# A change to a kernel

A Trainium2 kernel in raw Bass for eight cores. Each change is traced through the code before it is run; then its result is given, and at the end why.

## The inputs

From the reference program:

~~~python
D_MODEL = 1024
BATCH = 1
SEQ = 1024
DEPTH = 2
CONV_WIDTH = 5
NORM_EPS = 1e-5
SSD_HEADS = 16
SSD_HEAD_DIM = 64
SSD_INNER = SSD_HEADS * SSD_HEAD_DIM
SSD_STATE = 128
SSD_GROUPS = 2
SSD_CHUNK = 128
SSD_CONV_CH = SSD_INNER + 2 * SSD_GROUPS * SSD_STATE
GDN_HEADS = 8
GDN_HEAD_DIM = 128
GDN_INNER = GDN_HEADS * GDN_HEAD_DIM
GDN_CHUNK = 64
GDN_CONV_CH = 3 * GDN_INNER
EVEN_SPLITS = (SSD_INNER, SSD_CONV_CH, 2 * SSD_HEADS, GDN_CONV_CH, GDN_INNER, 2 * GDN_HEADS, 2 * GDN_HEADS)
EVEN_IN_COLS = sum(EVEN_SPLITS)
EVEN_MIX_WIDTH = SSD_INNER + GDN_INNER
ATTN_HEADS = 16
ATTN_KV_HEADS = 4
ATTN_REP = ATTN_HEADS // ATTN_KV_HEADS
ATTN_HEAD_DIM = 64
ATTN_WINDOW = 128
ATTN_BLOCK = ATTN_WINDOW
ATTN_SPLITS = (ATTN_HEADS * ATTN_HEAD_DIM, ATTN_KV_HEADS * ATTN_HEAD_DIM, ATTN_KV_HEADS * ATTN_HEAD_DIM)
ATTN_IN_COLS = sum(ATTN_SPLITS)
D_FF = 4 * D_MODEL
N_EVEN = (DEPTH + 1) // 2
N_ODD = DEPTH // 2
DEEPNORM_ALPHA = (2 * DEPTH) ** 0.25
~~~

The reference program's inputs, by name, type and shape, before any split over the cores:

~~~text
x: float32 [1, 1024, 1024]
even_w_in: float32 [1, 1024, 6720]
ssd_conv_w: float32 [1, 5, 1536]
ssd_conv_b: float32 [1, 1536]
ssd_dt_bias: float32 [1, 2, 16]
ssd_a_log: float32 [1, 2, 16]
ssd_d: float32 [1, 16]
ssd_norm_w: float32 [1, 1024]
gdn_conv_w: float32 [1, 5, 3072]
gdn_dt_bias: float32 [1, 2, 8]
gdn_a_log: float32 [1, 2, 8]
gdn_norm_w: float32 [1, 128]
even_w_out: float32 [1, 2048, 1024]
attn_w_qkv: float32 [1, 1024, 1536]
attn_sink: float32 [1, 16]
attn_w_o: float32 [1, 1024, 1024]
ln_mix_g: float32 [2, 1024]
ln_mix_b: float32 [2, 1024]
mlp_w1: float32 [2, 1024, 4096]
mlp_w2: float32 [2, 4096, 1024]
ln_ffn_g: float32 [2, 1024]
ln_ffn_b: float32 [2, 1024]
~~~

## The kernel

This version passes the check below. Parts that the changes do not touch are left out, as marked.

~~~python
from contextlib import ExitStack
import concourse.bass as bass
import concourse.mybir as mybir
import numpy as np
F32 = mybir.dt.float32
F32R = mybir.dt.float32r
ALU = mybir.AluOpType
ACT = mybir.ActivationFunctionType
AX = mybir.AxisListType.X
CORES = 8
P = 128
S = 1024
D = 1024
NT = S // P
NW = 3
NO = NT - NW
WIN = NW * P
# ... lines 18 to 23 left out
SSD_H, SSD_HD, SSD_G, SSD_N = 16, 64, 2, 128
SSD_GH = SSD_H // SSD_G
GDN_H, GDN_D = 8, 128
# ... lines 27 to 102 left out
class Tile:
    def __init__(self, n, slab, half, name, col, turn):
# ... lines 105 to 115 left out
        self.turned = {"B": 0, "C": SSD_G}[name] + col // P if name in ("B", "C") else None
# ... lines 117 to 136 left out
def bc_tiles(mem):
    n, m = 2 * SSD_G * WIN, NT * SSD_G * SSD_N
    return (mem["w_kv"][:, 0:n].rearrange("p (a s) -> p a s", s=WIN),
            mem["w_kv"][:, n:n + m].rearrange("p (t g n) -> p t g n", t=NT, g=SSD_G))
def phase_in(nc, A, mem):
    ps, ident, flags = mem["ps"], mem["ident"], mem["flags"]
# ... lines 143 to 153 left out
    with ExitStack() as ctx:
# ... lines 155 to 236 left out
        with nc.Block() as block:
            @block.sync
            def _(sp):
# ... lines 240 to 272 left out
                sp.dma_start(bt.rearrange("p t g n -> p t (g n)"), scr[:, :, SCR["B"]:SCR["B"] + SSD_G * SSD_N]).then_inc(s_bc, 16)
# ... lines 274 to 279 left out
            def _(pe):
                def narrow_products():
                    pe.wait_ge(s_wl, split_count(NARROW_AT))
                    for c in (0, *range(NW, NT)):
# ... lines 284 to 287 left out
                        at = 0 if c == 0 else c * P
                        out = ps[0:n, 6 + at // HALF, at % HALF:at % HALF + w]
# ... lines 290 to 361 left out
            def _(act):
# ... lines 363 to 442 left out
                def rows_out(t):
                    q = t.m % 2
                    for i, (c0, c1) in enumerate(t.units):
# ... lines 446 to 454 left out
                        if t.squares:
                            head, at = t.col // P, 0 if t.name == "k" else NT
                            act.wait_ge(s_tok, n)
                            for c in range(c0, c1):
                                last = act.activation(junk[:, c % 4, :], ps[:, 6 + n % 2, (c - c0) * P:(c - c0 + 1) * P], ACT.Square,
                                                      accum_out=mem["ssq"][:, head, at + c:at + c + 1])
# ... lines 461 to 500 left out
            def _(dve):
# ... lines 502 to 520 left out
                def narrow_chain():
# ... lines 522 to 525 left out
                    for chunks, to, at in ((slice(0, NW), slice(0, DECAYS), slice(0, DECAYS)),
                                           (slice(NW, NT), slice(0, SSD_H), slice(0, SSD_H)),
                                           (slice(NW, NT), slice(H0, H0 + GDN_H), slice(SSD_H, DIR_H))):
                        done(dve.tensor_tensor(pre[:, chunks, to], nps[:, chunks, at], bias[:, chunks, to], ALU.add))
# ... lines 530 to 592 left out
GRAMS = ((0, 1), (2, 3), (4, 5, 6, 7))
GDN_KEEP = 6
def key_at(t):
    return 2 * t if t < NW else NW + t
def first_pair(mem, h):
    u, n = NT + NW, 2 * NW * P
    at = NW * SSD_H * SSD_HD
    pair = mem["xs"][:, at + h * u * P:at + (h + 1) * u * P]
    at += 2 * u * P
    queries = mem["xs"][:, at + h * n:at + (h + 1) * n]
    return (pair.rearrange("p (u i) -> p u i", i=P), queries.rearrange("p (d t i) -> p d t i", d=2, t=NW))
def load_kq(sp, A, out, h, done):
    kt = A["kt"][h * P:(h + 1) * P, :]
    both = out[:, 0:2 * NW, :].rearrange("p (t a) i -> p a t i", a=2)
# ... lines 607 to 609 left out
def phase_ssd(nc, A, mem):
    ps, flags, y = mem["ps"], mem["flags"], mem["mix"]
    W = SSD_H * SSD_HD
    GW = W // SSD_G
    QH = 4
    QS = SSD_H // QH
    UNITS = 2 * NW
    RB = 4
    with ExitStack() as ctx:
# ... lines 619 to 622 left out
        ahead = mem["ahead"]
        state = sb("state", [P, 2, W])
        faded = sb("faded", [P, 2, SSD_G, GW])
        wgt, fade = sb("wgt", [P, NO, SSD_H]), sb("fade", [P, NO, SSD_H])
        oxe = sb("oxe", [P, 2, SSD_H, SSD_HD])
        xdt, xde = sb("xdt", [P, 2, SSD_H, SSD_HD]), sb("xde", [P, 2, SSD_H, SSD_HD])
        am, ed, sc = (sb(n, [P, QS, QH, P]) for n in ("am", "ed", "sc"))
        cbm = sb("cbm", [P, 2, SSD_G, P])
        part = sb("part", [P, 2, SSD_G, GW])
        drow = sb("drow", [P, SSD_H])
        wrow = sb("wrow", [P, W])
        sq = sb("sq", [P, GW])
        ss, rstd = sb("ss", [P, NW * SSD_G]), sb("rstd", [P, NW * SSD_G])
        eps = sb("eps", [P, 1])
        fall = part[0:GDN_H, :, :, :].rearrange("p d g n -> p (d g n)")[:, 0:(NT + NW) * P]
        s_xo = [sem(f"xo{i}") for i in range(NO)]
        s_sums = sem("sums")
        s_fall = sem("fall")
        s_kept = sem("kept")
        s_x = sem("x")
        s_z = sem("z")
        s_eps = sem("eps")
        s_wgt = sem("wgt_done")
        s_oxe = sem("oxe_done")
        s_onew = sem("onew")
        s_last = sem("last_gate")
        s_ahead = [sem(f"ahead{h}") for h in range(2)]
        s_kq = [sem(f"kq{h}") for h in range(2)]
        s_kk = sem("kk")
        s_km = sem("km")
        s_own = sem("own")
        s_prv = sem("prv")
        s_relu = sem("relu")
        s_decay = sem("decay")
        s_take = sem("take")
        s_y0 = sem("y0")
        s_xdt = sem("xdt_done")
        s_xde = sem("xde_done")
        s_cb = sem("cb")
        s_cbm = sem("cbm_done")
        s_am = sem("am_done")
        s_seg = sem("seg")
        s_exp = sem("exp")
        s_sc = sem("sc_done")
        s_diag = sem("diag")
        s_off = sem("off")
        s_part = sem("part_done")
        s_both = sem("both")
        s_y = sem("y_done")
        s_fade = sem("fade")
        s_new = sem("new")
        s_state = sem("state_done")
        s_gate = sem("gate")
        s_sq = sem("sq_done")
        s_rt = sem("rt")
        s_rs = sem("rs")
        s_nrm = sem("nrm")
        scr = A["scr"].rearrange("(t p) n -> p t n", p=P)
        DONE = (1, 2, 0)
        def chunk(n):
            return n // 2 if n % 2 == 0 else NW - 1 - n // 2
        def by_head(a):
            return a.rearrange("p (h c) -> p h c", c=SSD_HD)
# ... lines 686 to 691 stand in the diff
            @block.sync
            def _(sp):
                for i in range(NO):
                    sp.dma_start(xs[:, NW + i, :], scr[:, NW + i, SCR["xs"]:SCR["xs"] + W]).then_inc(s_xo[i], 16)
                sp.dma_start(xs[:, 0:NW, :], scr[:, 0:NW, SCR["xs"]:SCR["xs"] + W]).then_inc(s_x, 16)
                sp.dma_start(drow[:, :], A["ssd_d"].partition_broadcast(P)).then_inc(s_x, 16)
                sp.dma_start(z[:, :, :], scr[:, 0:NW, SCR["z"]:SCR["z"] + W]).then_inc(s_z, 16)
                sp.dma_start(wrow[:, :], A["ssd_norm_w"].partition_broadcast(P)).then_inc(s_z, 16)
                sp.wait_ge(s_fall, 1)
                sp.dma_start(A["fall"], fall[:, :]).then_inc(s_kept, 16)
                sp.wait_ge(s_kept, 16)
                for h in range(2):
                    sp.dma_start(ahead[:, 2 + h].rearrange("p u i -> p (u i)"), A["fall"][h, :].partition_broadcast(P)
                                 ).then_inc(s_ahead[h], 16)
                for h in range(2):
                    load_kq(sp, A, ahead[:, h], h, s_kq[h])
            @block.gpsimd
            def _(pool):
                pool.memset(eps[:, :], EPS).then_inc(s_eps, 1)
                pool.wait_ge(s_wgt, 2 * NO + 1)
                for i in range(NO):
                    pool.wait_ge(s_xo[i], 16)
                    if i >= 2:
                        pool.wait_ge(s_onew, i - 1)
                    pool.tensor_tensor(oxe[:, i % 2], by_head(xs[:, NW + i, :]),
                                       wgt[:, i, :].unsqueeze(2).broadcast_to(WIDE), ALU.mult).then_inc(s_oxe, 1)
                pool.wait_ge(s_x, 32)
                def skip(t):
                    pool.tensor_tensor(by_head(y[:, t, 0:W]), by_head(xs[:, t, :]),
                                       drow[:, :].unsqueeze(2).broadcast_to(WIDE), ALU.mult).then_inc(s_y0, 1)
                for n in range(UNITS):
                    d, t, last = n % 2, chunk(n), n >= UNITS - 2
                    if n >= 2:
                        pool.wait_ge(s_diag, 4 * (n - 1))
                    pool.tensor_tensor(xdt[:, d], by_head(xs[:, t, :]), cols("step", t, d).unsqueeze(2).broadcast_to(WIDE),
                                       ALU.mult).then_inc(s_xdt, 1)
                    if n < NW:
                        skip(chunk(n))
                    if last:
                        continue
                    if n >= 2:
                        pool.wait_ge(s_new, 2 * (n - 1))
                    pool.wait_ge(s_xdt, n + 1)
                    pool.tensor_tensor(xde[:, d], xdt[:, d], cols("eout", t, d).unsqueeze(2).broadcast_to(WIDE),
                                       ALU.mult).then_inc(s_xde, 1)
                    for g in range(SSD_G):
                        if n < 2:
                            pool.wait_ge(s_take, 2 * NO)
                        else:
                            pool.wait_ge(s_state, 2 * (n - 2) + g + 1)
                        pool.tensor_tensor(by_head(faded[:, d, g, :]), by_head(state[:, d, g * GW:(g + 1) * GW]),
                                           cols("etot", t, d, g).unsqueeze(2).broadcast_to(GROUP), ALU.mult).then_inc(s_fade, 1)
                pool.memset(mem["xown"][:, :], 0.0).then_inc(s_own, 1)
                pool.wait_ge(s_z, 32)
                for t in DONE[:2]:
                    pool.wait_ge(s_y, (8, 10, 12)[DONE.index(t)])
                    pool.tensor_tensor(y[:, t, 0:W], y[:, t, 0:W], z[:, t, :], ALU.mult).then_inc(s_gate, 1)
            @block.tensor
            def _(pe):
                def outside(i):
                    pe.wait_ge(s_oxe, i + 1)
                    if i >= 2:
                        pe.wait_ge(s_take, 2 * (i - 1))
                    for g in range(SSD_G):
                        last = pe.matmul(ps[:, 6 - 2 * (i % 2) + g, :], bt[:, NW + i, g, :],
                                         oxe[:, i % 2].rearrange("p h c -> p (h c)")[:, g * GW:(g + 1) * GW],
                                         start=True, stop=True)
                    last.then_inc(s_onew, 1)
                def gram(n):
                    t = chunk(n)
                    if n >= 1:
                        pe.wait_ge(s_cbm, n)
                    for g in range(SSD_G):
                        last = pe.matmul(ps[:, 0, g * P:(g + 1) * P], bct[:, g, t * P:(t + 1) * P],
                                         bct[:, SSD_G + g, t * P:(t + 1) * P], start=True, stop=True)
                    last.then_inc(s_cb, 1)
                def seg(n, q):
                    Q = n * QS + q
                    pe.wait_ge(s_am, Q + 1)
                    if Q >= 2:
                        pe.wait_ge(s_exp, Q - 1)
                    pe.matmul(ps[:, 1 + q % 2, :], mem[PAST[n % 2]][:, :], am[:, q].rearrange("p h l -> p (h l)"),
                              start=True, stop=True).then_inc(s_seg, 1)
                def off(n, g):
                    d, t = n % 2, chunk(n)
                    if n < 2:
                        pe.wait_ge(s_take, 2 * NO)
                    else:
                        pe.wait_ge(s_state, 2 * (n - 2) + g + 1)
                    if n >= 1:
                        pe.wait_ge(s_part, 2 * (n - 1) + g + 1)
                    pe.matmul(ps[:, 5 + g, :], bct[:, SSD_G + g, t * P:(t + 1) * P], state[:, d, g * GW:(g + 1) * GW],
                              start=True, stop=True).then_inc(s_off, 1)
                def diag(n, q):
                    pe.wait_ge(s_sc, n * QS + q + 1)
                    pe.wait_ge(s_xdt, n + 1)
                    if n >= 1 and q % 2 == 0:
                        pe.wait_ge(s_both, 2 * (n - 1) + q // 2 + 1)
                    for k in range(QH):
                        h = q * QH + k
                        last = pe.matmul(ps[:, 3 + q // 2, (h % 8) * SSD_HD:(h % 8 + 1) * SSD_HD],
                                         sc[:, q, k, :], xdt[:, n % 2, h, :], start=True, stop=True)
                    last.then_inc(s_diag, 1)
                def new(n, g):
                    pe.wait_ge(s_xde, n + 1)
                    if g == 0 and n >= 2:
                        pe.wait_ge(s_state, 2 * n - 1)
                    if g == 1:
                        pe.wait_ge(s_part, 2 * n + 1)
                    pe.matmul(ps[:, 7 - 2 * g, :], bt[:, chunk(n), g, :],
                              xde[:, n % 2].rearrange("p h c -> p (h c)")[:, g * GW:(g + 1) * GW],
                              start=True, stop=True).then_inc(s_new, 1)
                def falls():
                    dec = mem["dec"]
                    for u in range(NT + NW):
                        d, t = (0, u) if u < NT else (1, u - NT)
                        c = H0 + d * GDN_H
                        pe.matmul(ps[0:GDN_H, 3 + u // 4, u % 4 * P:(u % 4 + 1) * P], dec[:, t, c:c + GDN_H], mem[WITHIN[d]][:, :],
                                  start=True, stop=True)
                    out = ps[:, 2, 0:2 * NT * GDN_H].rearrange("p (t c) -> p t c", c=2 * GDN_H)
                    for d, n in ((0, NT), (1, NW)):
                        c = H0 + d * GDN_H
                        last = pe.matmul(out[:, 0:n, d * GDN_H:(d + 1) * GDN_H], mem[WITHIN[d]][:, :], dec[:, 0:n, c:c + GDN_H],
# ... lines 815 to 829 stand in the diff
                gram(0)
                outside(0)
                seg(0, 0)
                pe.wait_ge(s_fall, 3)
                seg(0, 1)
                for i in range(1, NO):
                    outside(i)
                for n in range(UNITS):
                    last, fresh = n == UNITS - 1, n < UNITS - 2
                    if n >= 1 and n - 1 < UNITS - 2:
                        pe.wait_ge(s_state, 2 * n)
                    off(n, 0)
                    off(n, 1)
                    if not fresh:
# ... lines 844 to 855 stand in the diff
                    if not last:
                        seg(n + 1, 0)
                    if fresh:
                        new(n, 1)
                    else:
                        delta_gram(n % 2, 2)
# ... lines 862 to 867 stand in the diff
                    d, t = n % 2, chunk(n)
                    if n >= 1:
                        act.wait_ge(s_seg, (n - 1) * QS + q + 1)
                    for k in range(QH):
                        c = d * SSD_H + q * QH + k
                        last = act.activation(am[:, q, k, :], mem[WITHIN[d]][:, :], ACT.Copy, scale=mem["dec"][:, t, c:c + 1])
                    last.then_inc(s_am, 1)
                act.wait_ge(s_sums, 1)
                act.activation(fall[:, :], ps[0:GDN_H, 3:6, :].rearrange("p b i -> p (b i)")[:, 0:(NT + NW) * P], ACT.Copy
                               ).then_inc(s_fall, 1)
                at = ps[:, 2, 0:2 * NT * GDN_H].rearrange("p (t c) -> p t c", c=2 * GDN_H)
                for d, n in ((0, NT), (1, NW)):
                    c = slice(d * GDN_H, (d + 1) * GDN_H)
                    act.activation(mem["at"][:, 0:n, c], at[:, 0:n, c], ACT.Copy).then_inc(s_fall, 1)
                for q in range(QS):
                    masks(0, q)
                def decays(k):
                    for i in range(2 * k, min(2 * k + 2, 2 * (NT + NW))):
                        h, u = divmod(i, NT + NW)
                        t, c = (u, h) if u < NT else (u - NT, h + GDN_H)
                        if u == 0:
                            act.wait_ge(s_ahead[h], 16)
                        last = act.activation(ahead[:, 2 + h, u, :], ahead[:, 2 + h, u, :], ACT.Relu, scale=-1.0,
                                              bias=mem["at"][:, t, c:c + 1])
                        if u == NT + NW - 1:
                            last.then_inc(s_relu, 1)
                def decay_exps(h):
                    act.wait_ge(s_relu, h + 1)
                    act.activation(ahead[:, 2 + h], ahead[:, 2 + h], ACT.Exp, scale=-1.0).then_inc(s_decay, 1)
                for n in range(UNITS):
                    if n >= 3 and n - 3 < 2:
                        decay_exps(n - 3)
                    for q in range(QS):
                        Q = n * QS + q
                        act.wait_ge(s_seg, Q + 1)
                        if n >= 1:
                            act.wait_ge(s_sc, Q - QS + 1)
                        act.activation(ed[:, q].rearrange("p h l -> p (h l)"), ps[:, 1 + q % 2, :], ACT.Exp).then_inc(s_exp, 1)
                        if n < UNITS - 1:
                            masks(n + 1, q)
                        if n >= 1:
                            decays(QS * (n - 1) + q)
                for j, t in enumerate(DONE):
                    if j < NW - 1:
                        act.wait_ge(s_gate, j + 1)
                    act.wait_ge(s_eps, 1)
                    for g in range(SSD_G):
                        if j == NW - 1:
                            act.wait_ge(s_last, g + 1)
                        k = SSD_G * j + g
                        if k >= 1:
                            act.wait_ge(s_sq, k)
                        act.activation(sq[:, :], y[:, t, g * GW:(g + 1) * GW], ACT.Square, accum_out=ss[:, k:k + 1]
                                       ).then_inc(s_sq, 1)
                    k = SSD_G * j
                    act.wait_ge(s_sq, k + SSD_G)
                    act.activation(rstd[:, k:k + SSD_G], ss[:, k:k + SSD_G], ACT.Sqrt, bias=eps[:, 0:1], scale=1.0 / GW
                                   ).then_inc(s_rt, 1)
            @block.vector
            def _(dve):
                etot = mem["etot"][:, NW:, 0:SSD_H]
# ... lines 929 to 956 left out
                def outside(i):
                    new = ps[:, 6 - 2 * (i % 2):8 - 2 * (i % 2), :].rearrange("p g n -> p (g n)")
                    dve.wait_ge(s_onew, i + 1)
                    for d in range(2):
                        flag = flags[:, F_SIDE + d * NO + i:F_SIDE + d * NO + i + 1]
                        if i == 0:
                            dve.tensor_scalar(state[:, d, :], new, flag, None, ALU.mult).then_inc(s_take, 1)
                        else:
                            dve.wait_ge(s_take, 2 * (i - 1) + d + 1)
                            dve.scalar_tensor_tensor(out=state[:, d, :], in0=new, scalar=flag, in1=state[:, d, :], op0=ALU.mult,
                                                     op1=ALU.add).then_inc(s_take, 1)
                def masked(n):
                    d = n % 2
                    dve.wait_ge(s_cb, n + 1)
                    dve.tensor_tensor(cbm[:, d], ps[:, 0, 0:SSD_G * P].rearrange("p (g l) -> p g l", g=SSD_G),
                                      mem[WITHIN[d]][:, :].unsqueeze(1).broadcast_to([P, SSD_G, P]), ALU.mult).then_inc(s_cbm, 1)
                def score(n, q):
                    Q = n * QS + q
                    dve.wait_ge(s_exp, Q + 1)
                    if n >= 1:
                        dve.wait_ge(s_diag, Q - QS + 1)
                    dve.wait_ge(s_cbm, n + 1)
                    dve.tensor_tensor(sc[:, q], ed[:, q], cbm[:, n % 2, q // 2, :].unsqueeze(1).broadcast_to([P, QH, P]),
                                      ALU.mult).then_inc(s_sc, 1)
                def from_state(n, g):
                    d, t = n % 2, chunk(n)
                    dve.wait_ge(s_off, 2 * n + g + 1)
                    dve.tensor_tensor(by_head(part[:, d, g, :]), by_head(ps[:, 5 + g, :]),
                                      cols("ein", t, d, g).unsqueeze(2).broadcast_to(GROUP), ALU.mult).then_inc(s_part, 1)
                def to_y(n, g):
                    d, t = n % 2, chunk(n)
                    dve.wait_ge(s_part, 2 * n + g + 1)
                    dve.wait_ge(s_diag, n * QS + 2 * g + 2)
                    dve.tensor_tensor(part[:, d, g, :], ps[:, 3 + g, :], part[:, d, g, :], ALU.add).then_inc(s_both, 1)
                    dve.wait_ge(s_both, 2 * n + g + 1)
                    out = y[:, t, g * GW:(g + 1) * GW]
                    if n < NW:
                        dve.wait_ge(s_y0, n + 1)
                    if n >= NW:
                        dve.wait_ge(s_y, 2 * (UNITS - 1 - n) + g + 1)
                    dve.tensor_tensor(out, out, part[:, d, g, :], ALU.add).then_inc(s_y, 1)
                def to_state(n, g):
                    d = n % 2
                    dve.wait_ge(s_fade, 2 * n + g + 1)
                    dve.wait_ge(s_new, 2 * n + g + 1)
                    dve.tensor_tensor(state[:, d, g * GW:(g + 1) * GW], ps[:, 7 - 2 * g, :], faded[:, d, g, :], ALU.add
                                      ).then_inc(s_state, 1)
                def last_gate(g):
                    out = (slice(None), DONE[-1], slice(g * GW, (g + 1) * GW))
                    dve.wait_ge(s_z, 32)
                    dve.wait_ge(s_y, 2 * (UNITS - 1) + g + 1)
                    dve.tensor_tensor(y[out], y[out], z[out], ALU.mult).then_inc(s_last, 1)
                def normed(j):
                    t, k = DONE[j], SSD_G * j
                    dve.wait_ge(s_rt, j + 1)
                    dve.reciprocal(rstd[:, k:k + SSD_G], rstd[:, k:k + SSD_G]).then_inc(s_rs, 1)
                    dve.wait_ge(s_rs, j + 1)
                    dve.wait_ge(s_z, 32)
                    for g in range(SSD_G):
                        out = y[:, t, g * GW:(g + 1) * GW]
# ... lines 1017 to 1036 stand in the diff
                    last.then_inc(s_km, 1)
                masked(0)
                for i in range(NO):
                    outside(i)
                    if i in (1, 2):
                        score(0, i - 1)
                dve.wait_ge(s_kept, 16)
                for n in range(UNITS):
# ... lines 1045 to 1054 stand in the diff
                        normed(0)
                    if not last:
                        masked(n + 1)
                    if fresh:
                        to_state(n, 0)
                        to_state(n, 1)
# ... lines 1061 to 1072 stand in the diff
                dve.wait_ge(s_nrm, NW * SSD_G)
def phase_gdn(nc, A, mem):
    ps, ident, flags, mix = mem["ps"], mem["ident"], mem["flags"], mem["mix"]
    B = 32
    NB = P // B
    LN = 2 * (B - 1)
    U = NT + NW
    SLOT = 16
    DIRS = (range(0, NT), range(NT, U))
    QUADS = ((0, 0, 4), (0, 4, NT), (1, NT, U))
    NQ = len(QUADS)
    PAIRS = GDN_H // 2
    KEEP = GDN_KEEP
    FINISH, PERIOD = 36, 44
    BEATS = 64 + FINISH + PERIOD * PAIRS
    with ExitStack() as ctx:
        ph = Phase(nc, ctx, "gd")
        sb, sem = ph.sb, ph.sem
        khat = mem["xt1"][:, 0:2 * NT * P].rearrange("p (s t i) -> p s t i", s=2, t=NT)
        diagonal = mem["xown"][:, :].rearrange("p (u k) -> p u k", u=B)
        tmp = mem["xt1"][:, 2 * NT * P:2 * NT * P + 256]
        vn = mem["xown_t"][:, :].rearrange("p (s d a i) -> p s d a i", s=2, d=2, a=2)
        v = sb("v", [P, 2, NT, P])
        early = mem["w_kv"][:, 0:2 * U * P + 2 * NW * P]
        kqp, kqs = mem["ahead"][:, 0:2], sb("kqs", [P, 2, U, P])
        later = mem["xs"][:, 0:4 * 2 * NW * P].rearrange("p (h d t i) -> p h d t i", h=4, d=2, t=NW)
        own_nt, own_qk = sb("nt", [P, KEEP - 2, U, P]), sb("qk", [P, GDN_H - KEEP, 2, NW, P])
        nt = [first_pair(mem, r)[0] for r in range(2)] + [own_nt[:, r] for r in range(KEEP - 2)]
        qk = ([first_pair(mem, h)[1] for h in range(2)] + [later[:, h] for h in range(4)]
              + [own_qk[:, h] for h in range(GDN_H - KEEP)])
        ut = early[:, 0:2 * U * P].rearrange("p (s u i) -> p s u i", s=2, u=U)
        near, far = (mix[:, n, 0:D].rearrange("p (u i) -> p u i", i=P) for n in range(2)), mix[:, 2, 0:D]
        near = tuple(near)
        far = far.rearrange("p (u i) -> p u i", i=P)
        low, inv = sb("low", [P, 2, B, B]), sb("inv", [P, 2, B, B])
        y5, x = sb("y5", [P, 2, U, P]), sb("x", [P, 2, U, P])
        xt = early[:, 2 * U * P:].rearrange("p (s t i) -> p s t i", s=2, t=NW)
        t64 = y6 = sb("t64", [P, 2, U, 64])
        ed = mem["ahead"][:, 2:4]
        blocks = sb("blocks", [P, U, B])
        st = sb("st", [P, 2, 2, P])
        rest = mem["xt1"][:, 2 * NT * P + 256:].rearrange("p (n i) -> p n i", i=P)
        rv, run, orv = rest[:, 0:4].rearrange("p (s d) i -> p s d i", s=2), rest[:, 4:6], sb("orv", [P, 2, P])
        ovn = mem["xs"][:, (NT - 1) * D + 3 * D // 4:NT * D].rearrange("p (s i) -> p s i", s=2)
        nein, gain, bout, einq = mem["nein"], mem["gain"], mem["bout"], mem["einq"]
        def two(name):
            return [sem(f"{name}{s}") for s in range(2)]
        s_own = sem("own")
        s_inv = [sem("inv0"), sem("inv1")]
        s_pre = sem("pre")
        s_ys = sem("ys")
        s_kq = [sem(f"kq{n}") for n in range(4)]
        s_vo, s_kho, s_vw, s_khw = two("vo"), two("kho"), two("vw"), two("khw")
        s_cs = two("cs")
        s_fall = sem("fall")
        s_exp = sem("exp")
        s_kk = sem("kk")
        s_km = sem("km")
        s_qk = sem("qk_done")
        s_nfo = sem("diagonal_fwd")
        s_nf = sem("diagonal_done")
        s_low = sem("low_done")
        s_ln = sem("ln")
        s_xs = sem("xs_done")
        s_x, s_cp = two("x_done"), two("copied")
        s_pxt, s_xt = two("pxt"), two("xt_done")
        s_py5, s_y5 = two("py5"), two("y5_done")
        s_pu5, s_u5 = two("pu5"), two("u5_done")
        s_pt5, s_t5 = two("pt5"), two("t5_done")
        s_py6, s_y6 = two("py6"), two("y6_done")
        s_pu6, s_u6 = two("pu6"), two("u6_done")
        s_oks, s_orv, s_otr = two("oks"), two("orv_done"), two("otr")
        s_ovn, s_oc = two("ovn_done"), two("oc")
        s_run, s_take = two("run_done"), two("take")
        s_ks, s_rv, s_tr = two("ks"), two("rv_done"), two("tr")
        s_vn, s_c = two("vn_done"), two("c")
        s_st, s_o = two("st_done"), two("o_done")
        scr = A["scr"].rearrange("(t p) n -> p t n", p=P)
        def finish_at(p):
            return FINISH + PERIOD * p
        def prepare_at(h):
            p, s = h // 2, h % 2
            if p == 0:
                return 0
            return 2 + 5 * (h - 2) if h < KEEP else finish_at(0) + 41 + 13 * s
        def blocks_at(p):
            return max(prepare_at(2 * p + 1) + 11, finish_at(p - 2) + 3) if p else 1
        def due(items, beat):
            for n, item, *args in items:
                if n == beat:
                    item(*args)
        def in_beats(scan, finish, prepare, blocks=lambda p: []):
            scans = [(finish_at(p), scan(p)) for p in range(PAIRS)]
            ends = [(finish_at(h // 2), finish(h)) for h in range(GDN_H)]
            starts = [(prepare_at(h), prepare(h)) for h in range(GDN_H)]
            turns = [(blocks_at(p), blocks(p)) for p in range(PAIRS)]
            for beat in range(BEATS):
                for first, items in scans + ends + turns + starts:
                    due(items, beat - first)
        OUT, WINDOW = 27, 45
        def scan_items(outside, window):
            items = []
            for i in range(NO):
                for k, step in enumerate(outside):
                    items += [(OUT + 4 * i + k, step, s, i) for s in range(2)]
            for j in range(NW):
                for k, step in window:
                    items += [(WINDOW + 3 * j + k, step, s, j) for s in range(2)]
            return items
        def solved(p, s, u0, u1):
            if p % 2:
                return ut[:, s, u0:u1, :]
            return near[s][:, u0:u1, :] if u0 < NT else far[:, 3 * s + u0 - NT:3 * s + u1 - NT, :]
        def chunk(u):
            return u if u < NT else u - NT
        def column(name, t, c):
            return mem[name][:, t, c:c + 1]
        def odd(d, first):
            return (d + first) % 2 * B
        def half(a, at):
            return a.rearrange("p t (a c i) -> p t a c i", a=2, c=2)[:, :, :, at // B, :]
        def gram_bank(h, m):
            return (NQ * h + m) % 2
        def use_bank(h):
            return 2 + h % 2
        def enter_bank(s):
            return 4 + s
        def leave_bank(s):
            return 6 + s
        def way(j, d):
            return j if d == 0 else NW - 1 - j
        with nc.Block() as block:
            @block.sync
            def _(sp):
                def load_prepare(h):
                    if h > 1:
                        sp.wait_ge(s_kk, NQ * (h - 1))
                        sp.sem_inc(s_own, 1)
                    load_kq(sp, A, kqp[:, h % 2], h, s_kq[h % 2])
                    if h > 1:
                        sp.wait_ge(s_km, NQ * (h - 1))
                        sp.sem_inc(s_own, 1)
                    sp.dma_start(ed[:, h % 2].rearrange("p u i -> p (u i)"), A["fall"][h, :].partition_broadcast(P)
                                 ).then_inc(s_cs[h % 2], 16)
                def load_scan(h):
                    if h > 1:
                        sp.wait_ge(s_c[h % 2], NW * (h // 2))
                        sp.sem_inc(s_own, 1)
                    load_kq(sp, A, kqs[:, h % 2], h, s_kq[2 + h % 2])
# ... lines 1222 to 1239 left out
                for h in range(2):
                    sp.sem_inc(s_kq[h], 48)
                    sp.sem_inc(s_kk, NQ)
                    sp.sem_inc(s_km, NQ)
# ... lines 1244 to 1284 left out
            def _(pe):
                def prepare(h):
                    r = h % 2
                    def gram(m):
                        g = NQ * h + m
                        if g >= 2:
                            pe.wait_ge(s_km, g - 1)
                        if m == 0:
                            pe.wait_ge(s_kq[r], 48 * (h // 2 + 1))
                        for t in GRAMS[m]:
                            i, n = key_at(t), 2 if t < NW else 1
                            at = (i - key_at(GRAMS[m][0])) * P
                            last = pe.matmul(ps[:, gram_bank(h, m), at:at + n * P], kqp[:, r, i, :],
                                             kqp[:, r, i:i + n, :].rearrange("p a i -> p (a i)"), start=True, stop=True)
                        last.then_inc(s_kk, 1)
                    return [(0, gram, 0), (2, gram, 1), (4, gram, 2)] if h > 1 else []
                def finish(h):
                    p, s = h // 2, h % 2
                    xs_, b, r = x[:, s], use_bank(h), h % KEEP
                    def um(u):
                        return solved(p, s, u, u + 1)[:, 0]
                    def m5t(d):
                        if d == 0:
                            pe.wait_ge(s_x[s], NB * p + NB)
                            pe.wait_ge(s_km, NQ * h + NQ)
# ... lines 1310 to 1364 left out
                def scan(p):
                    def outside_keys(s, i):
# ... lines 1367 to 1369 left out
                        pe.matmul(ps[:, enter_bank(s), 0:P], kqs[:, s, key_at(NW + i), :], run[:, s, :],
# ... lines 1371 to 1425 left out
            def _(act):
                def prepare(h):
                    g = h % 2
                    def falls():
                        act.wait_ge(s_cs[g], 16 * (h // 2))
                        for u in range(U):
                            c = h + (0 if u < NT else GDN_H)
                            last = act.activation(ed[:, g, u, :], ed[:, g, u, :], ACT.Relu, scale=-1.0,
                                                  bias=column("at", chunk(u), c))
# ... lines 1435 to 1441 left out
                    def gather():
                        if h > 0:
                            act.wait_ge(s_nf, h)
                        act.wait_ge(s_km, NQ * h + NQ)
                        for b in range(NB):
                            q = slice(b * B, (b + 1) * B)
                            last = act.activation(blocks[q, :, :], nt[h % KEEP][q, :, q], ACT.Copy)
                        last.then_inc(s_nfo, 1)
                    return [(-2, falls), (-1, exps), (6, gather)] if h > 1 else [(0, exps), (0, gather)]
                def finish(h):
# ... lines 1452 to 1472 left out
                    def y5_out(d):
                        n = len(DIRS[d])
                        act.wait_ge(s_py5[s], 2 * p + d + 1)
                        for a in range(2):
                            to, at = slice(64 * a + odd(d, 1), 64 * a + odd(d, 1) + B), 64 * a + odd(d, 0)
                            last = act.activation(y5[to, s, DIRS[d].start:DIRS[d].stop, at:at + B],
# ... lines 1479 to 1519 left out
            def _(dve):
                rn = mem["rn"]
                def prepare(h):
                    r, g, p, s = h % KEEP, h % 2, h // 2, h % 2
                    def masked(m):
                        dve.wait_ge(s_kk, NQ * h + m + 1)
                        dve.wait_ge(s_exp, h + 1)
                        if m == 0 and h >= KEEP:
                            dve.wait_ge(s_py6[s], 2 * (p - KEEP // 2) + 2)
                        b = gram_bank(h, m)
                        near = [t for t in GRAMS[m] if t < NW]
                        for t in GRAMS[m]:
                            at = (key_at(t) - key_at(GRAMS[m][0])) * P
                            for d in range(2 if t < NW else 1):
                                last = dve.scalar_tensor_tensor(
                                    out=nt[r][:, d * NT + t, :], in0=ps[:, b, at:at + P],
                                    scalar=gain[:, t, h + d * GDN_H:h + d * GDN_H + 1], in1=ed[:, g, d * NT + t, :],
                                    op0=ALU.mult, op1=ALU.mult)
                        if near:
                            n = len(near)
                            queries = ps[:, b, 0:2 * n * P].rearrange("p (t a i) -> p t a i", t=n, a=2)[:, :, 1, :]
                            for d in range(2):
                                last = dve.tensor_tensor(qk[h][:, d, near[0]:near[0] + n, :], queries,
                                                         ed[:, g, d * NT + near[0]:d * NT + near[0] + n, :], ALU.mult)
                        last.then_inc(s_km, 1)
                    def past():
                        dve.wait_ge(s_km, NQ * h + 2)
# ... lines 1547 to 1549 left out
                    def turn_blocks():
# ... lines 1551 to 1553 left out
                        at = s * SLOT
                        dve.transpose(diagonal[:, at:at + NT, :], blocks[:, 0:NT, :])
                        dve.tensor_copy(diagonal[:, at + NT:at + U, :], blocks[:, NT:, :]).then_inc(s_nf, 1)
# ... lines 1557 to 1567 left out
                def finish(h):
# ... lines 1569 to 1579 left out
                    def u5(d):
# ... lines 1581 to 1584 left out
                        at = half(solved(p, s, DIRS[d].start, DIRS[d].stop), odd(d, 1))
                        dve.tensor_tensor(at, at, ps[:, use_bank(h), 0:n * 64].rearrange("p (t a i) -> p t a i", t=n, a=2),
# ... lines 1587 to 1735 left out
    ps, ident, mix, flags = mem["ps"], mem["ident"], mem["mix"], mem["flags"]
# ... lines 1737 to 2134 left out
def phase_layer1(nc, A, mem, out):
    ps, ident, flags = mem["ps"], mem["ident"], mem["flags"]
# ... lines 2137 to 2148 left out
    with ExitStack() as ctx:
# ... lines 2150 to 2155 left out
        near = sb("near", [P, WIN])
# ... lines 2157 to 2237 left out
        with nc.Block() as block:
# ... lines 2239 to 2261 left out
            def _(pool):
                pool.memset(eps[:, :], EPS).then_inc(s_eps, 1)
                pool.iota(near[:, :], pattern=[[-1, WIN]], base=0, channel_multiplier=1,
# ... lines 2265 to 2270 left out
            def _(pe):
# ... lines 2272 to 2276 left out
                def queries(s):
# ... lines 2278 to 2315 left out
                queries(0)
                scores(0)
                queries(1)
# ... lines 2319 to 2457 left out
            def _(dve):
# ... lines 2459 to 2468 left out
                done(dve.tensor_scalar(near[:, :], near[:, :], shift[:, 0:1], None, ALU.add))
                done(dve.scalar_tensor_tensor(out=away, in0=near[:, :], scalar=-1.0, in1=near[:, :], op0=ALU.mult,
                                              op1=ALU.min))
                done(dve.tensor_scalar(far, away, float(-P), FAR, ALU.is_lt, ALU.mult))
                done(dve.tensor_tensor(near[:, :], away, far, ALU.add))
                dve.wait_ge(s_sink, 16)
                def softmax(g):
# ... lines 2476 to 2479 left out
                    for r in range(REP):
                        k = g * REP + r
                        dve.scalar_tensor_tensor(out=prob[:, g % 2, r, :], in0=near[:, :], scalar=slope[:, k:k + 1],
# ... lines 2483 to 2550 left out
def build(nc, A, out):
    Phase.used = []
    with ExitStack() as ctx:
        s_out = nc.alloc_semaphore(name="out_stored")
        mem = {"s_out": s_out, "ps": ctx.enter_context(nc.psum_tensor("ps", [P, 8, HALF], F32))}
# ... lines 2556 to 2560 left out
        for name, shape in (("scr", (S, SCR_COLS)), ("scr_t", (2 * SSD_G * P, WIN)),
# ... lines 2562 to 2565 left out
        with ExitStack() as part:
            for name, shape in (("le", [P, P]), ("gt", [P, P]), ("ge", [P, P]), ("lt", [P, P]),
                                ("step", [P, NT, STEPS]), ("beta", [P, NT, 2 * GDN_H]),
                                ("dec", [P, NT, DECAYS]), ("ein", [P, NT, DECAYS]), ("eout", [P, NT, DECAYS]),
                                ("etot", [P, NT, DECAYS]), ("ssq", [P, GDN_H, NT + NW]), ("rn", [P, GDN_H, NT + NW]), ("at", [P, NT, 2 * GDN_H])):
# ... lines 2571 to 2575 left out
            with ExitStack() as heads:
                for name, shape in (("ahead", [P, 4, NT + NW, P]), ("nein", [P, NT, 2 * GDN_H]), ("gain", [P, NT, 2 * GDN_H]),
# ... lines 2578 to 2601 left out
        both = np.concatenate([s[0], s[1], g[0], g[1]])
# ... lines 2603 to 2658 left out
~~~

## The check

Each version is built for the chip and then run in the instruction-level simulator with its race detector on. The run must end, and the outputs must be finite and agree with the reference within bounds. A version can fail by a data race, a semaphore race, a deadlock, NaN or inf, wrong values, a read of memory that it has not written, or a refusal by the build. The simulator fills memory that was never written with NaN and refuses most reads of bytes that still belong to an earlier tile.

## Change 1, to the kernel above

~~~diff
--- before.py
+++ after.py
@@ -686,6 +686,11 @@
         def cols(name, t, d, g=None):
             c = d * SSD_H
             return mem[name][:, t, c:c + SSD_H] if g is None else mem[name][:, t, c + g * SSD_GH:c + (g + 1) * SSD_GH]
+        PARTS = ((0, 1), (2,), (3, 4, 5, 6), (7,))
+        def room(m):
+            return ps[:, 7, :] if m % 2 == 0 else ps[:, 0, SSD_G * P:]
+        def room_at(m, t):
+            return (key_at(t) - key_at(PARTS[m][0])) * P
         WIDE = [P, SSD_H, SSD_HD]
         GROUP = [P, SSD_GH, SSD_HD]
         with nc.Block() as block:
@@ -815,15 +820,14 @@
                                          start=True, stop=True)
                     last.then_inc(s_sums, 1)
                 def delta_gram(h, m):
-                    k = len(GRAMS) * h + m
-                    if k >= 1:
-                        pe.wait_ge(s_km, k)
+                    k = len(PARTS) * h + m
+                    if k >= 2:
+                        pe.wait_ge(s_km, k - 1)
                     if m == 0:
                         pe.wait_ge(s_kq[h], 48)
-                    for t in GRAMS[m]:
+                    for t in PARTS[m]:
                         i, n = key_at(t), 2 if t < NW else 1
-                        at = (i - key_at(GRAMS[m][0])) * P
-                        last = pe.matmul(ps[:, 7, at:at + n * P], ahead[:, h, i, :],
+                        last = pe.matmul(room(m)[:, room_at(m, t):room_at(m, t) + n * P], ahead[:, h, i, :],
                                          ahead[:, h, i:i + n, :].rearrange("p a i -> p (a i)"), start=True, stop=True)
                     last.then_inc(s_kk, 1)
                 falls()
@@ -844,12 +848,12 @@
                         delta_gram(n % 2, 0)
                     diag(n, 0)
                     seg(n, 2)
+                    if not fresh:
+                        delta_gram(n % 2, 1)
                     diag(n, 1)
                     seg(n, 3)
                     if fresh:
                         new(n, 0)
-                    else:
-                        delta_gram(n % 2, 1)
                     if not last:
                         gram(n + 1)
                     diag(n, 2)
@@ -862,6 +866,8 @@
                     if not last:
                         seg(n + 1, 1)
                     diag(n, 3)
+                    if not fresh:
+                        delta_gram(n % 2, 3)
             @block.scalar
             def _(act):
                 def masks(n, q):
@@ -1017,20 +1023,20 @@
                         dve.scalar_tensor_tensor(out=out, in0=out, scalar=rstd[:, k + g:k + g + 1],
                                                  in1=wrow[:, g * GW:(g + 1) * GW], op0=ALU.mult, op1=ALU.mult).then_inc(s_nrm, 1)
                 def delta_masked(h, m):
-                    dve.wait_ge(s_kk, len(GRAMS) * h + m + 1)
+                    dve.wait_ge(s_kk, len(PARTS) * h + m + 1)
                     dve.wait_ge(s_decay, h + 1)
                     dve.wait_ge(s_prv, 6)
-                    near = [t for t in GRAMS[m] if t < NW]
-                    for t in GRAMS[m]:
-                        at = (key_at(t) - key_at(GRAMS[m][0])) * P
+                    near = [t for t in PARTS[m] if t < NW]
+                    for t in PARTS[m]:
+                        at = room_at(m, t)
                         for d in range(2 if t < NW else 1):
                             last = dve.scalar_tensor_tensor(
-                                out=first_pair(mem, h)[0][:, d * NT + t, :], in0=ps[:, 7, at:at + P],
+                                out=first_pair(mem, h)[0][:, d * NT + t, :], in0=room(m)[:, at:at + P],
                                 scalar=gain[:, t, h + d * GDN_H:h + d * GDN_H + 1], in1=ahead[:, 2 + h, d * NT + t, :],
                                 op0=ALU.mult, op1=ALU.mult)
                     if near:
                         n = len(near)
-                        queries = ps[:, 7, 0:2 * n * P].rearrange("p (t a i) -> p t a i", t=n, a=2)[:, :, 1, :]
+                        queries = room(m)[:, 0:2 * n * P].rearrange("p (t a i) -> p t a i", t=n, a=2)[:, :, 1, :]
                         for d in range(2):
                             last = dve.tensor_tensor(first_pair(mem, h)[1][:, d, near[0]:near[0] + n, :], queries,
                                                      ahead[:, 2 + h, d * NT + near[0]:d * NT + near[0] + n, :], ALU.mult)
@@ -1045,10 +1051,12 @@
                     last, fresh = n == UNITS - 1, n < UNITS - 2
                     from_state(n, 0)
                     from_state(n, 1)
+                    if not fresh:
+                        delta_masked(n % 2, 0)
                     score(n, 2)
                     to_y(n, 0)
                     if not fresh:
-                        delta_masked(n % 2, 0)
+                        delta_masked(n % 2, 1)
                     score(n, 3)
                     if last:
                         last_gate(0)
@@ -1061,12 +1069,12 @@
                     if not last:
                         score(n + 1, 0)
                     if not fresh:
-                        delta_masked(n % 2, 1)
+                        delta_masked(n % 2, 2)
                     if not last:
                         score(n + 1, 1)
                     to_y(n, 1)
                     if not fresh:
-                        delta_masked(n % 2, 2)
+                        delta_masked(n % 2, 3)
                 last_gate(1)
                 normed(1)
                 normed(2)
~~~

### Trace

1. The hunks in order.
 - Hunk 1 adds `PARTS`, `room(m)` (even m: PSUM bank 7; odd m: bank 0 from column `SSD_G * P` = 256) and `room_at`.
 - Hunk 2: `delta_gram` indexes by `len(PARTS)` = 4, waits `s_km` at k-1 from k = 2, and writes `room(m)`.
 - Hunk 3: on the PE, `delta_gram(n % 2, 1)` moves before `diag(n, 1)`.
 - Hunk 4: `delta_gram(n % 2, 3)` is added after `diag(n, 3)`.
 - Hunk 5: `delta_masked` takes `PARTS`, `room` and `room_at`; it touches `s_kk`, `s_km` and the `first_pair` tiles.
 - Hunks 6 and 7: on the DVE, part 0 goes before `score(n, 2)`, part 1 after `to_y(n, 0)`, part 2 after `score(n + 1, 0)`, part 3 after `to_y(n, 1)`.

2. Shapes. `key_at` gives 0, 2, 4, 6, 7, 8, 9, 10 for t = 0 to 7.
 - Part 0 (t = 0, 1): offsets 0 and 256, each 256 wide, so 512 columns of bank 7.
 - Part 1 (t = 2): offset 0, width 256, so bank 0 columns 256 to 511.
 - Part 2 (t = 3 to 6): offsets 0, 128, 256, 384, so 512 columns of bank 7.
 - Part 3 (t = 7): 128 columns, bank 0 columns 256 to 383.
 Each matmul output stays inside one bank. The query view for part 1 has n = 1 and takes 256 columns, and `near[0]` = 2 selects slot 2. Every t from 0 to 7 occurs once, so the `first_pair` tiles receive the same set of writes as before. Each DVE op has one PSUM tensor input, with `ahead` from SBUF. Shapes and operands close.

3. Does `start=True` in the upper half of bank 0 spoil `gram`'s lower half? The Trainium skill's PSUM page says that such a matmul clears written-bits over the whole bank, not data. `gram` and `delta_gram` are each single `start=True, stop=True` matmuls, so no later accumulation uses those bits. Values are safe.

4. Reuse of the two rooms. k = 4h + m. k = 0 and 1 have no `s_km` wait; k = 2 waits 1, k = 3 waits 2, k = 4 waits 3, k = 7 waits 6. Part k's room was last used by part k-2, whose `delta_masked` brings `s_km` to k-1. So within the delta parts a room is rewritten only after its reader. Before k = 0, bank 7 held `new(3, 0)`; at n = 4 the PE executes `pe.wait_ge(s_state, 2 * n)` = 8, which covers `to_state(3, 0)`. Bank 7 closes.

5. Can the new orders deadlock? Non-fresh units are n = 4 and 5.
 - PE at n = 4: off, off, part 0, diag 0, seg 2, part 1, diag 1, seg 3, gram(5), diag 2, seg(5,0), part 2, seg(5,1), diag 3, part 3.
 - DVE at n = 4: from_state twice, part 0, score 2, to_y 0, part 1, score 3, masked(5), score(5,0), part 2, score(5,1), to_y 1, part 3.
 `delta_masked(0, 0)` needs `s_kk` 1, issued before `diag(4, 0)`, and `s_decay` 1, from ACT's n = 3. `to_y(4, 0)` needs `s_diag` 18; `diag(4, 1)` needs `s_sc` 18, given by `score(4, 1)` during DVE's n = 3. Part 2 on the PE needs `s_km` 1 only. Part 3 on the PE needs `s_km` 2, after `to_y(4, 0)`, which is already satisfiable. DVE part 3 needs `s_kk` 4, after `diag(4, 3)`, which needs `score(4, 3)`.
 At n = 5, part 0 waits `s_km` 3 and part 1 waits 4, both from DVE's n = 4. `delta_masked(1, 0)` needs `s_decay` 2, from the start of ACT's n = 4. No cycle appears.

6. Bank 0 now has two users, so its bank-level order matters. First pair: `masked(4)` reads columns 0 to 255 on the DVE; `delta_gram(0, 1)` writes 256 to 511. k = 1 has no `s_km` wait. The PE has, however, passed `diag(4, 0)` with `pe.wait_ge(s_sc, n * QS + q + 1)` = 17. `score(4, 0)`, which supplies it, itself executed `dve.wait_ge(s_cbm, n + 1)` = 5, so `masked(4)` had finished. This pair is ordered.

7. Second pair: `delta_masked(0, 1)` on the DVE reads bank 0 from column 256; `gram(5)` on the PE writes `ps[:, 0, g * P:(g + 1) * P]`, columns 0 to 255 of the same bank and all partitions. What holds `gram(5)` back? Its only wait is `pe.wait_ge(s_cbm, n)` with n = 5, already met in step 6. The instructions between part 1 and it add these waits:
 - `diag(4, 1)`: `s_sc` 18 and `s_xdt` 5; q is odd, so no `s_both` wait.
 - `seg(4, 3)`: `s_am` 20 and `s_exp` 18.
 `s_sc` 18 comes from the DVE's n = 3. `s_am` 20 is `masks(4, 3)`, behind `s_seg` 16; the exponent that brings `s_exp` to 18 needs `s_seg` 18 and `s_sc` 14. None follows `delta_masked(0, 1)`, which brings `s_km` to 2.

8. Could the opposite order hold, with the DVE read waiting for `gram(5)`? `delta_masked(0, 1)` waits `s_kk` 2, incremented by part 1's matmul, before `gram(5)`. Ahead of it, `to_y(4, 0)` waits `s_diag` 18, also before `gram(5)`. `s_cb` 6 is awaited only later, in `masked(5)`. So neither direction is ordered. Once `diag(4, 1)` completes, the DVE runs the two `to_y` ops and then part 1's four reads, while the PE runs `seg(4, 3)` and then `gram(5)`; overlap is allowed.

9. Do disjoint columns make that harmless? The Trainium skill's PSUM page says that a TensorE write and a VectorE read in the same bank and quadrant collide even at disjoint columns, raise an error and can corrupt the read. So disjoint bytes do not close it. In the version before, `delta_gram` used only bank 7, with a full `s_km` wait between parts, so this pair did not exist.

10. Third pair: `masked(5)` reads bank 0 columns 0 to 255 while `delta_gram(0, 3)` writes columns 256 to 383. The PE write waits `s_km` 2 and, through `diag(4, 3)`, `s_sc` 20. On the DVE, `score(4, 3)` supplies 20 and `masked(5)` comes right after it. `s_cbm` 6 is not awaited before part 3, and `masked(5)` waits only `s_cb` 6. This second pair is also unordered in the same bank.

11. Remaining places. At n = 5 there is no further `gram` or `masked`. `delta_gram(1, 1)` waits `s_km` 4, which follows `masked(5)` on the DVE. Each of `s_kk` and `s_km` has one incrementing engine and is reached in order, so no semaphore race shows. The decay and gain operands read by `delta_masked` keep their former `s_decay` and `s_prv` waits.

12. Weighing. Shapes, values and progress hold. Bank 0 gains a PE write against a DVE read with no ordering, in steps 7 and 10, the first met being `gram(5)` against `delta_masked(0, 1)` in unit 4. Ordering by bank is missing on every schedule, though the instants may miss each other on some. The forecast is a race reported as a PSUM bank conflict; a pass remains possible only if the detector judges by bytes or by an overlap that does not happen.

Verdict before the run: it fails with a data race (chance of passing: 17 in 100).

### Result

The version failed with a data race.

~~~text
PsumBankConflict: PSUM bank conflict (core 0): DVE READ(ps) and the earlier PE WRITE(ps) both use PSUM bank 0, partitions 0-31, and nothing orders them: the earlier instruction is PE instruction #3237 and engine DVE is only synchronized with PE instructions through #3234.
Prior Instruction I-6122 :  PE Matmult out=[dt.float32@ps_set+128:[[4096, 128], [1, 128]]] in=[dt.float32@w_kv_set+1152:[[4096, 128], [1, 128]], dt.float32@w_kv_set+384:[[4096, 128], [1, 128]]] start_tensor_calc=True stop_tensor_calc=True tile_size=(128, 128) tile_position=(0, 0)  update:S[sd_cb]++1
Current Instruction I-6692 : DVE TensorScalarPtr wait:S[sd_prv]>=6 out=[dt.float32@xs_set+3328:[[8192, 128], [1, 128]]] in=[dt.float32@ps_set+256:[[4096, 128], [1, 128]], dt.float32@gain_set+32:[[128, 128], [1, 1]], dt.float32@ahead_set+3072:[[5632, 128], [1, 128]]] op0=AluOpType.mult reverse0=False op1=AluOpType.mult reverse1=False apply_transpose=False is_tensor_scalar_addr=False is_scalar_tensor_tensor=True is_tensor_tensor_scan=False negate_second_output=False 
~~~

## Trying a fix

Steps 7 to 9 found it: #3237 is `gram(5)`'s second matmul, `update:S[sd_cb]`, and I-6692 is `delta_masked(0, 1)`'s first read, at `ps_set+256`; DVE knows PE only through #3234, the end of `diag(4, 1)`. Step 10's pair needs its own order. The repair keeps both rooms.

~~~diff
--- before.py
+++ after.py
@@ -856,4 +856,6 @@
                         new(n, 0)
                     if not last:
+                        if not fresh:
+                            pe.wait_ge(s_km, len(PARTS) * (n % 2) + 2)
                         gram(n + 1)
                     diag(n, 2)
@@ -868,4 +870,5 @@
                     diag(n, 3)
                     if not fresh:
+                        pe.wait_ge(s_cbm, UNITS)
                         delta_gram(n % 2, 3)
             @block.scalar
~~~

`gram(5)` now follows `delta_masked(0, 1)` through `s_km` 2, and part 3 follows `masked(5)` through `s_cbm` 6. The risk is a deadlock. The DVE reaches `s_km` 2 with parts 0 and 1, `seg(4, 2)` and `diag(4, 1)`, all issued earlier, and `masked(5)` needs only `gram(5)` after `score(4, 3)`. In unit 5 `s_cbm` is already 6. A second race, hidden by the first and touching left-out lines, remains possible but seems unlikely. Chance of passing: 90 in 100.

The patched version passed the check.

The run confirms that the patched version builds, ends without a reported race and gives values within bounds; it was not run on a chip. The patch cures the fault with two real orderings. It gives up the overlap of `gram(5)` with `delta_masked(0, 1)` and that of part 3 with `masked(5)`, and keeps both rooms. In unit 5 the `s_cbm` wait adds nothing. Neither hunk was tested alone.

## Why change 1 failed

The deciding rule comes from the Trainium skill's PSUM page: a TensorE write and a VectorE read must be ordered per bank and quadrant, even on disjoint columns. In the original kernel the same `gram` lines were safe, because `delta_gram` used only bank 7.

A chip would be harmed when the accesses overlap: the page gives an error status and wrong data for the colliding read.

The trace in hindsight. The forecast was right. Steps 7 and 8 decided it, naming exactly the reported pair, and step 9 supplied the bank rule.

The result settles step 12's doubt whether the detector judges by bytes: a write of columns 128 to 255 against a read from 256 was still refused. Step 10's second pair, `masked(5)` against `delta_gram(0, 3)`, was not shown by the failing run, but the code leaves it unordered. The patched version does not have it, since the PE waits for `s_cbm` 6 before part 3.

To carry over. When a change moves a matmul output into spare columns of a PSUM bank already in use, check every TensorE write there against every VectorE or ScalarE read or write of that bank that shares a 32-partition quadrant with it, in both directions, for a wait that orders them; disjoint columns do not suffice.
